# A change to a kernel

A Trainium2 kernel in Tile. Each change is traced through the code before it is run; then its result is given, and at the end why.

## The inputs

From the reference program:

~~~python
D_MODEL = 1024
BATCH = 1
SEQ = 1024
DEPTH = 1
MIX_WIDTH = D_MODEL
ATTN_WIDTH = MIX_WIDTH // 2
ATTN_HEADS = 8
ATTN_HEAD_DIM = ATTN_WIDTH // ATTN_HEADS
DILATED_PATTERNS = ((128, 1), (512, 4), (2048, 16))
ATTN_BLOCK = 128
ATTN_PAD_UNIT = ATTN_BLOCK * 16
HGRN_WIDTH = MIX_WIDTH - ATTN_WIDTH
HGRN_EXPAND = 128
HGRN_HEADS = HGRN_WIDTH // HGRN_EXPAND
HGRN_FDIM = HGRN_EXPAND
HGRN_IDIM = HGRN_WIDTH // HGRN_HEADS
HGRN_CHUNK = 64
D_FF = 2816
CONV_WIDTH = 3
NORM_EPS = 1e-6
IN_SIZES = (ATTN_WIDTH, ATTN_WIDTH, ATTN_WIDTH, HGRN_WIDTH, HGRN_WIDTH, HGRN_WIDTH, HGRN_WIDTH)
IN_TOTAL = sum(IN_SIZES)
IN_SPLITS = [sum(IN_SIZES[:j + 1]) for j in range(len(IN_SIZES) - 1)]
kernel_name = 'hybrid_dilated_attn_hgrn2_convglu'
_drawn_inputs = setup_inputs
def setup_inputs(seed: int = 0) -> dict:
    key = jax.random.key(seed)
    ks = jax.random.split(key, 13)
    f32 = jnp.float32
    nrm = lambda k, shape: jax.random.normal(k, shape, f32)
    return {
        'x': nrm(ks[0], (BATCH, SEQ, D_MODEL)),
        'norm1_g': 1.0 + 0.02 * nrm(ks[1], (DEPTH, D_MODEL)),
        'w_in': nrm(ks[2], (DEPTH, D_MODEL, IN_TOTAL)) * D_MODEL ** -0.5,
        'attn_norm_g': 1.0 + 0.02 * nrm(ks[3], (DEPTH, ATTN_WIDTH)),
        'hgrn_norm_g': 1.0 + 0.02 * nrm(ks[4], (DEPTH, HGRN_WIDTH)),
        'hgrn_lb_logits': 0.1 * nrm(ks[5], (DEPTH + 1, HGRN_WIDTH)),
        'w_out': nrm(ks[6], (DEPTH, MIX_WIDTH, D_MODEL)) * MIX_WIDTH ** -0.5,
        'norm2_g': 1.0 + 0.02 * nrm(ks[7], (DEPTH, D_MODEL)),
        'w_up': nrm(ks[8], (DEPTH, D_MODEL, 2 * D_FF)) * D_MODEL ** -0.5,
        'conv_w': nrm(ks[9], (DEPTH, CONV_WIDTH, D_FF)) * CONV_WIDTH ** -0.5,
        'conv_b': 0.02 * nrm(ks[10], (DEPTH, D_FF)),
        'w_down': nrm(ks[11], (DEPTH, D_FF, D_MODEL)) * D_FF ** -0.5,
        'final_norm_g': 1.0 + 0.02 * nrm(ks[12], (D_MODEL,)),
    }
def setup_inputs(seed=0):
    import zlib
    import numpy as np
    out = dict(_drawn_inputs(seed))
    spreads = {}
    factors = {'attn_norm_g': 4.947,
     'hgrn_norm_g': 8.0,
     'hgrn_lb_logits': 8.0,
     'norm2_g': 4.371,
     'conv_b': 6.374,
     'final_norm_g': 2.895}
    for name, (base, spread) in spreads.items():
        noise = np.random.default_rng([zlib.crc32(name.encode()), seed]).standard_normal(out[name].shape)
        drawn = base * np.exp(spread * noise) if base else spread * noise
        out[name] = __import__('jax').numpy.asarray(drawn.astype(out[name].dtype))
    for name, factor in factors.items():
        out[name] = (out[name] * factor).astype(out[name].dtype)
    return out
~~~

## The kernel

This version passes the check below. Parts that the changes do not touch are left out, as marked.

~~~python
import math
from contextlib import ExitStack
import concourse.bass as bass
import concourse.tile as tile
from concourse import mybir
from concourse._compat import with_exitstack
from concourse.masks import make_identity
F32 = mybir.dt.float32
F32R = mybir.dt.float32r
I32 = mybir.dt.int32
AF = mybir.ActivationFunctionType
ALU = mybir.AluOpType
PSUM = bass.MemoryType.PSUM
P = 128
SEQ = 1024
DM = 1024
NCT = DM // P
H2 = 512
NH = 8
DH = 64
NG = 4
NFF = 22
EPS = 1e-6
KS = 3
GB = 3
BIG = 1e30
V_G1 = 0
V_AG = 8
V_HG = 12
V_LB = 16
V_G2 = 24
V_CW = 32
V_CB = V_CW + 3 * NFF
V_GF = V_CB + NFF
V_N = V_GF + 8
def f32(ap):
    return ap.bitcast(F32)
class Ring:
    RAWS, DEPTH = 5, 5
    def __init__(self, nc, pool, plan):
        self.nc, self.pool = nc, pool
        self.plan, self.at, self.live, self.n = list(plan), 0, {}, 0
        self.raws = 0
        self.aside = {}
    def raw(self, src=None):
        t = self.pool.tile([P, H2], F32, tag="raw", name=f"raw{self.raws}", bufs=self.RAWS)
        self.raws += 1
        if src is not None:
            t = t[:, : src.shape[-1]]
            self.nc.sync.dma_start(t, src)
        return t
    def fill(self, count=99):
        while count and self.at < len(self.plan):
            key, src = self.plan[self.at]
            other = key in self.aside
            if (other and self.aside[key] is None) or (not other and self.n == self.DEPTH):
                return
            count -= 1
            i = self.at
            self.at += 1
            raw = src(self) if callable(src) else self.raw(src)
            w = raw.shape[-1]
            if other:
                hi, lo = self.aside[key](i)
            else:
                self.n += 1
                hi = self.pool.tile([P, H2], F32R, tag="whi", name=f"whi{i}", bufs=self.DEPTH)
                lo = self.pool.tile([P, H2], F32R, tag="wlo", name=f"wlo{i}", bufs=self.DEPTH)
            self.nc.scalar.copy(hi[:, :w], raw)
            self.nc.gpsimd.tensor_sub(lo[:, :w], raw, f32(hi[:, :w]))
            self.live[key] = (hi, lo)
    def get(self, key):
        return self.live[key]
    def done(self, key):
        del self.live[key]
        self.n -= key not in self.aside
        self.fill()
class Mix:
    def __init__(self, nc, w):
        self.nc, self.w = nc, w
    def part(self, i):
        return self.w[:, KS * P * i : KS * P * (i + 1)]
    def a11(self, ring):
        self.g0, self.v0, self.v1 = (ring.raw(self.part(i)) for i in range(3))
        return self.g0
    def s1(self, ring):
        self.s = ring.raw()[:, : KS * P]
        self.nc.vector.tensor_add(self.s, self.v0, self.v1)
        self.nc.vector.tensor_sub(self.v0, self.g0, self.v0)
        return self.s
    def s2(self, ring):
        self.nc.vector.tensor_sub(self.s, self.s, self.g0)
        return self.s
    def a12(self, ring):
        self.g1 = ring.raw(self.part(3))
        return self.g1
    def s3(self, ring):
        return self.v0
    def s4(self, ring):
        self.nc.vector.tensor_sub(self.s, self.g1, self.s)
        return self.s
    def a22(self, ring):
        return self.v1
class Fill:
    def __init__(self):
        self.q, self.credit = [], 0.0
    def add(self, *gens):
        self.q += gens
    def run(self, us=1e9):
        self.credit += us
        while self.q and self.credit > 0:
            c = next(self.q[0], None)
            if c is None:
                self.q.pop(0)
            else:
                self.credit -= c
        if us > 1e6:
            self.credit = 0.0
@with_exitstack
def hybrid_kernel(ctx: ExitStack, tc: tile.TileContext, xT, w_qk, w_tok, w_hg, w_out, w_up,
                  w_down, vecs, amask, hmask, out):
    nc = tc.nc
    PE, DVE, ACT, POOL = nc.tensor, nc.vector, nc.scalar, nc.gpsimd
    ctx.enter_context(tc.manual_schedule(engines={mybir.EngineType.PE}))
    def pool(name, side, **kw):
        return tc.tile_pool(name=name, bufs=1, side=side, reuse_waits="tile", **kw)
# ... lines 127 to 129 left out
    vec = cpool.tile([P, V_N], F32, name="vec")
    ident = cpool.tile([P, P], F32, name="ident")
    ones = cpool.tile([P, P], F32, name="ones")
    lb = cpool.tile([P, 2 * NG], F32, name="lb")
    epst = cpool.tile([P, 1], F32, name="epst")
    R1T = cpool.tile([P, 8], F32, name="R1T")
# ... lines 136 to 139 left out
    plan = []
    def want(key, src):
        plan.append(((key, 0), src[:, 0:H2]))
        plan.append(((key, 1), src[:, H2 : 2 * H2]))
    def want_tok(key, g):
        for i in range(4):
            plan.append(((key, i), w_tok[g, i // 2, :, (i % 2) * H2 : (i % 2 + 1) * H2]))
    def want_hg(kind, h):
        want((kind, h), w_hg[4 * {"hq": 0, "hf": 1, "hg": 2}[kind] + h])
# ... lines 149 to 169 left out
    for hf in range(2):
        for d in range(0, NCT, 2):
            for part in range(2):
                for e in (d, d + 1):
                    plan.append(((("out", hf, e), part), w_out[e, :, part * H2 : (part + 1) * H2]))
    def want_down(fs):
        for i in range(2):
            for f in fs:
                plan.append(((("dn", f), i), w_down[f, :, i * H2 : (i + 1) * H2]))
    def part(f, i):
        return w_up[f, :, KS * P * i : KS * P * i + (KS * P if i < 4 else H2)]
    for f in range(NFF):
        if f < 2:
            plan += [((x, f), part(f, i)) for x, i in (("a11", 0), ("a12", 3), ("pl", 4), ("a21", 1), ("a22", 2))]
        else:
            m = Mix(nc, w_up[f])
            plan += [((x, f), getattr(m, x)) for x in ("a11", "a12", "s1", "s2")]
            plan += [(("pl", f), part(f, 4))] + [((x, f), getattr(m, x)) for x in ("s4", "s3", "a22")]
        if f >= 2 and f % 2 == 0:
            want_down((f - 2, f - 1))
    want_down((NFF - 2, NFF - 1))
    ring = Ring(nc, ringp, plan)
    def col(j):
        return vec[:, j : j + 1]
    def rstd(y, ms, t, ss, inv):
        ACT.activation(t, ss, AF.Ln, bias=epst, scale=inv)
        ACT.activation(y, t, AF.Exp, scale=-0.5)
        DVE.tensor_scalar(ms, ss, inv, EPS, op0=ALU.mult, op1=ALU.add)
        DVE.tensor_mul(t, y, y)
        DVE.scalar_tensor_tensor(ms, t, -0.5, ms, op0=ALU.mult, op1=ALU.mult)
        DVE.scalar_tensor_tensor(y, ms, 1.5, y, op0=ALU.add, op1=ALU.mult)
        return y
    rv_cm = pool("rv", "right")
    rv = rv_cm.__enter__()
    def rtile(name, dt=F32):
        return rv.tile([P, H2], dt, tag="r", name=name, bufs=8)
    def vtile(shape, dt, name):
        return rv.tile(shape, dt, tag="v", name=name, bufs=2)
    u_cm = pool("u", "left")
    up_ = u_cm.__enter__()
    uhi = up_.tile([P, NCT, SEQ], F32R, name="uhi")
    ulo = up_.tile([P, NCT, SEQ], F32R, name="ulo")
    R1 = up_.tile([P, SEQ], F32, name="R1")
    ps1_cm = pool("ps1", "left", space=PSUM)
    ps1 = ps1_cm.__enter__()
    def bank(tag, name):
        return ps1.tile([P, H2], F32, tag=tag, name=name, bufs=2)
    at_cm = pool("at", "right")
    at = at_cm.__enter__()
    TB = 3
    def aside(i):
        return tuple(at.tile([P, H2], F32R, tag=x, name=f"{x}w{i}", bufs=TB) for x in ("th", "tl"))
    ring.aside = {(("qk", 1), i): aside for i in range(2)}
    early = [(x, 1) for x in ("a11", "a12", "pl")]
    for key in early:
        ring.aside[key] = None
    nc.sync.dma_start(vec, vecs)
    xts = {}
    for hf in range(2):
        xts[hf] = vtile([P, NCT, H2], F32, f"xt{hf}")
        for c in range(NCT):
            nc.sync.dma_start(xts[hf][:, c], xT[c, :, halves[hf]])
            if hf == 0 and c in (0, 3):
                ring.fill(2)
    ring.fill()
    sums = {}
    def scale_x(hf, c):
        t = halves[hf]
        x = xts[hf][:, c]
        ACT.mul(uhi[:, c, t], x, col(V_G1 + c))
        DVE.scalar_tensor_tensor(ulo[:, c, t], x, col(V_G1 + c), f32(uhi[:, c, t]), op0=ALU.mult, op1=ALU.subtract)
    def square_x(hf, c):
        x = xts[hf][:, c]
        if c == 0:
            sums[hf] = rtile(f"sums{hf}")
            ACT.activation(sums[hf], x, AF.Square)
        else:
            sq = rtile(f"sq{hf}_{c}")
            ACT.activation(sq, x, AF.Square)
            (POOL if c in (2, 4) else DVE).tensor_add(sums[hf], sums[hf], sq)
    def rms1(hf):
        ss = bank("t", f"ss{hf}")
        PE.matmul(ss, ones, sums[hf], start=True, stop=True)
        st = bank("t", f"sst{hf}")
        for i in range(4):
            PE.matmul(st[:, i : i + 1], sums[hf][:, i * P : (i + 1) * P], ones[:, 0:1], start=True, stop=True)
        rstd(R1[:, halves[hf]], rtile(f"ms{hf}"), rtile(f"rt{hf}"), ss, 1.0 / DM)
        tm = cpool.tile([P, 8], F32, name=f"rst{hf}")
        rstd(R1T[:, 4 * hf : 4 * hf + 4], tm[:, 0:4], tm[:, 4:8], st[:, 0:4], 1.0 / DM)
    for c in range(NCT):
        scale_x(0, c)
    for c in range(NCT):
        square_x(0, c)
    def dense(key, hf, evac, last, tag="mm"):
        t = halves[hf]
        ps = bank(tag, f"p{key}{hf}".translate({ord(x): "_" for x in "(', )"}))
# ... lines 266 to 274 left out
        evac(ps)
    def tok(key, t, evac, last):
        ps = bank("mm", f"p{key}_{t}")
        tk = slice(t * P, (t + 1) * P)
# ... lines 279 to 289 left out
        key = f"{kind}_{i}"
# ... lines 291 to 304 left out
    raw = {}
    vs = {}
    iv = None
    if True:
        mask = at.tile([P, SEQ], F32, name="mask")
        nc.sync.dma_start(mask, amask)
        NQ = 2
        kls = []
        for i in range(NQ):
            kl = at.tile([P, SEQ], F32R, name=f"kl{i}")
# ... lines 315 to 317 left out
        def qk_half(h, hf, last, tag="mm"):
            t = halves[hf]
            def evac(ps):
                if hf == 0:
                    qk[h] = (at.tile([P, SEQ], F32R, tag="qs", name=f"qs{h}", bufs=NQ),
                             at.tile([P, SEQ], F32R, tag="kh", name=f"kh{h}", bufs=NQ), kls[h % NQ])
                qs, kh, kl = qk[h]
                x = at.tile([P, H2], F32, tag="x", name=f"x{h}_{hf}")
# ... lines 326 to 333 left out
        def qk_block(h):
            return [qk_half(h, 0, False), qk_half(h, 1, True)]
        def v_evac(g):
            def evac(t, ps):
                if g not in vs:
                    vs[g] = vtile([P, 8, 4, P], F32R, f"v{g}")
                dst = vs[g][:, t]
                src = ps[:, :256].rearrange("p (h e) -> p h e", h=4)
                ACT.mul(dst[:, :, 0:64], src, R1T[:, t : t + 1])
                DVE.scalar_tensor_tensor(dst[:, :, 64:128], src, R1T[:, t : t + 1], f32(dst[:, :, 0:64]),
                                         op0=ALU.mult, op1=ALU.subtract)
            return evac
        def score_steps(h, j):
            Ps = []
            qs, kh, kl = qk[h]
            for i in range(2):
                qb = 2 * j + i
                n = (qb + 1) * P
                Pt = at.tile([P, (5 + i + 2 * (j % 2)) * P], F32, tag=f"P{j % 2}{i}", name=f"P{h}_{qb}")
                st = at.tile([P, 4], F32, tag="st", name=f"st{h}_{qb}", bufs=6)
                Ps.append(Pt)
                for k0 in range(0, n, H2):
                    w = min(n, k0 + H2) - k0
                    S = bank("s", f"S{h}_{qb}_{k0}")
# ... lines 358 to 373 left out
        def value_steps(h, j, Ps):
            A, B = Ps
            O = bank("o", f"O{h}_{j}")
            V = vs[h // 4]
            parts = {}
            def tr(i):
                T = bank("t", f"T{h}_{j}_{i}")
# ... lines 381 to 391 left out
                th = at.tile([P, H2], F32R, tag="th", name=f"th{h}_{j}_{i}", bufs=TB)
                tl = at.tile([P, H2], F32R, tag="tl", name=f"tl{h}_{j}_{i}", bufs=TB)
# ... lines 394 to 396 left out
            def pv(i):
                th, tl = parts.pop(i)
                last = i == j
                v0, v1 = V[:, 2 * i, h % 4, :], V[:, 2 * i + 1, h % 4, :]
                PE.matmul(O[:, 0:256], v0, th[:, 0:256], start=(i == 0), stop=False)
                PE.matmul(O[:, 0:256], v0, tl[:, 0:256], start=False, stop=False)
                o_, m_ = (O[:, 0:256], slice(256, 512)) if not last else (O[:, 128:256], slice(256, 384))
                PE.matmul(o_, v1, th[:, m_], start=False, stop=False)
                PE.matmul(o_, v1, tl[:, m_], start=False, stop=last)
            def end():
                ot = at.tile([64, 256], F32, tag="ot", name=f"ot{h}_{j}", bufs=2)
                ACT.copy(ot, O[64:128, 0:256])
                r0 = 64 * (h % 2)
                DVE.tensor_add(raw[h // 2, j // 2][r0 : r0 + 64, (j % 2) * 256 : (j % 2 + 1) * 256], O[0:64, 0:256], ot)
# ... lines 411 to 417 left out
        def late_pv():
            pv, i, end = pending.pop(0)
            pv(i)
            if end:
                end()
        def iv_evac(g):
            def evac(t, ps):
                nonlocal iv
                if iv is None:
                    iv = vtile([P, 8, 512], F32, "iv")
                ACT.mul(iv[:, t, 256 * g : 256 * (g + 1)], ps[:, :256], R1T[:, t : t + 1])
            return evac
        lo4, hi4, all8 = range(4), range(4, 8), range(8)
        v0 = [tok("V0", t, v_evac(0), t == 7) for t in all8]
        for hf in range(2):
# ... lines 433 to 496 left out
    attn_lo = mix.tile([P, 4, SEQ], F32R, name="attn_lo")
    rec_hi0 = mix.tile([P, 4, H2], F32R, name="rec_hi0")
    def gtile(name, dt=F32):
        return mix.tile([P, H2], dt, tag="g", name=name, bufs=4)
# ... lines 501 to 503 left out
    with pool("hg", "right") as hg:
        hm = hg.tile([P, P], I32, name="hm")
        nc.sync.dma_start(hm, hmask)
        def ht(tag, nm, bufs=1):
            return hg.tile([P, H2], F32, tag=tag, name=nm, bufs=bufs)
        def sigmoid(dst, src):
            ACT.activation(dst, src, AF.Exp, scale=-1.0)
            ACT.activation(dst, dst, AF.Ln, bias=1.0)
            ACT.activation(dst, dst, AF.Exp, scale=-1.0)
        gate = {}
        def f_half(h, hf, last):
            def evac(ps):
                nm = f"{h}_{hf}"
                A, B = ht("A", "A" + nm, 2), ht("B", "B" + nm, 2)
                DVE.tensor_mul(A, ps, R1[:, halves[hf]])
                DVE.tensor_scalar_max(A, A, -40.0)
                sigmoid(A, A)
                DVE.tensor_scalar(A, A, lb[:, NG + h : NG + h + 1], lb[:, h : h + 1], op0=ALU.mult, op1=ALU.add)
                DVE.tensor_scalar(B, A, -1.0, 1.0, op0=ALU.mult, op1=ALU.add)
                ACT.activation(A, A, AF.Ln)
                gate[h, hf] = [A, B]
            return dense(("hf", h), hf, evac, last)
        def q_half(h, hf, last):
            def evac(ps):
                nm = f"{h}_{hf}"
                E, F = ht("E", "E" + nm, 2), ht("F", "F" + nm)
                DVE.tensor_mul(E, ps, R1[:, halves[hf]])
                DVE.tensor_scalar_max(F, E, -40.0)
                sigmoid(F, F)
                POOL.tensor_mul(E, E, F)
                gate[h, hf].append(E)
            return dense(("hq", h), hf, evac, last)
        G = {}
        def g_half(h, hf, last):
            def evac(ps):
                nm = f"{h}_{hf}"
                g_, F = gtile("G" + nm) if h < 2 else rtile("G" + nm), ht("F", "Fg" + nm)
                DVE.tensor_mul(g_, ps, R1[:, halves[hf]])
                DVE.tensor_scalar_max(F, g_, -40.0)
                sigmoid(F, F)
                POOL.tensor_mul(g_, g_, F)
                G[h, hf] = g_
            return dense(("hg", h), hf, evac, last)
        def attn_norm(hf):
# ... lines 548 to 557 left out
            R = rstd(ht("rs_y", f"ray{hf}"), ht("rs_m", f"ram{hf}"), ht("F", f"rat{hf}"), ss, 1.0 / 512)
# ... lines 559 to 568 left out
        tm = hg.tile([P, NG], F32, name="lb_m")
        e01 = hg.tile([P, 2 * NG], F32, name="lb_e")
# ... lines 571 to 578 left out
        AT = hg.tile([P, 4, P], F32, name="AT")
        POOL.memset(AT, 0.0)
        state = {}
        def recur(h, hf):
            A, B, E = gate.pop((h, hf))
            nm = f"{h}_{hf}"
            C = ht("C", "C" + nm)
# ... lines 586 to 589 left out
            sm = hg.tile([P, 12], F32, tag="sm", name=f"sm{nm}", bufs=2)
# ... lines 591 to 593 left out
            ex = hg.tile([P, 12], F32, tag="ex", name=f"ex{nm}", bufs=2)
# ... lines 595 to 622 left out
            U = ht("rs_m", f"U{nm}").rearrange("p (c t) -> p c t", c=4)
# ... lines 624 to 631 left out
            if hf == 0:
                state[h] = hg.tile([P, P], F32, tag="carry", name=f"carry{h}", bufs=2)
# ... lines 634 to 647 left out
            R = rstd(ht("rs_y", f"rhy{nm}"), ht("rs_m", f"rhm{nm}"), ht("kT", f"rht{nm}"), ss, 1.0 / P)
# ... lines 649 to 653 left out
        def split_rec(hf):
            if hf == 1:
                rec_hi[1] = vtile([P, 4, H2], F32R, "rec_hi1")
            for h in range(NG):
                g_ = G.pop((h, hf))
                rec_lo[h, hf] = (gtile if hf else rtile)(f"rl{h}_{hf}", F32R)
                ACT.copy(rec_hi[hf][:, h], g_)
                DVE.tensor_sub(rec_lo[h, hf], g_, f32(rec_hi[hf][:, h]))
        def weave(chain, us, n, other=None, skip=0):
            for i, _ in enumerate(chain):
                fill.run(us / n)
                if other and i >= skip:
                    next(other, None)
            fill.run()
        norms = [attn_norm(hf) for hf in range(2)]
        for hf in range(2):
# ... lines 670 to 687 left out
        h_ = hp.tile([P, NCT, SEQ], F32, name="h")
        op_cm = pool("op", "left")
        op = op_cm.__enter__()
        def otile(tag, name, bufs):
            return op.tile([P, H2], F32, tag=tag, name=name, bufs=bufs)
        accs = {}
        def out_pair(hf, d0):
            t = halves[hf]
            ps, xr = {}, {}
            for part in range(2):
                for d in (d0, d0 + 1):
                    key = ("out", hf, d)
                    if part == 0:
                        xr[d] = otile("g", f"xr{hf}_{d}", GB)
                        nc.sync.dma_start(xr[d], xT[d, :, t])
                        ps[d] = bank("mm", f"po{hf}_{d}")
                    hi, lo = ring.get((key, part))
                    for c in range(4):
                        s = slice(c * P, (c + 1) * P)
                        if part == 0:
                            mhi, mlo = attn_hi[:, c, t], attn_lo[:, c, t]
                        else:
                            mhi, mlo = rec_hi[hf][:, c], rec_lo[c, hf]
                        PE.matmul(ps[d], hi[:, s], mhi, start=(part == 0 and c == 0), stop=False)
                        PE.matmul(ps[d], hi[:, s], mlo, start=False, stop=False)
                        PE.matmul(ps[d], lo[:, s], mhi, start=False, stop=(part == 1 and c == 3))
                        if c == 3:
                            ring.done((key, part))
                        yield 0.65
                    if part == 1:
                        DVE.tensor_add(h_[:, d, t], ps[d], xr[d])
                        sq = None if d == 0 else otile("w", f"sq2_{hf}_{d}", 2)
                        if d == 0:
                            accs[hf] = otile("q", f"acc{hf}", 2)
                            ACT.activation(accs[hf], h_[:, d, t], AF.Square)
                        else:
                            ACT.activation(sq, h_[:, d, t], AF.Square)
                            if d < NCT - 1:
                                POOL.tensor_add(accs[hf], accs[hf], sq)
                            else:
                                accs[hf, 1] = sq
        split_rec(0)
        fill.add(*[out_pair(0, d) for d in range(0, NCT, 2)])
        weave(recur(NG - 1, 1), 41.5, 5)
        split_rec(1)
    u2_cm = [pool(f"u2{hf}", "left") for hf in range(2)]
    u2 = [None, None]
    def norm2(hf):
        t = halves[hf]
        ss = bank("t", f"ss2_{hf}")
        PE.matmul(ss, ones, accs[hf], start=True, stop=False)
        PE.matmul(ss, ones, accs[hf, 1], start=False, stop=True)
        yield
        R = rstd(*(otile("cv", f"r2{x}_{hf}", 3) for x in "ymt"), ss, 1.0 / DM)
        for c in range(NCT):
            uf = otile("w", f"uf2_{hf}_{c}", 2)
            DVE.scalar_tensor_tensor(uf, h_[:, c, t], col(V_G2 + c), R, op0=ALU.mult, op1=ALU.mult)
            hi, lo = u2[hf][c]
            ACT.copy(hi, uf)
            DVE.tensor_sub(lo, uf, f32(hi))
        yield
    def operand(hf, n, tag):
        hi = u2p[hf].tile([P, n, H2], F32R, tag=tag + "h", name=f"{tag}h{hf}")
        lo = u2p[hf].tile([P, n, H2], F32R, tag=tag + "l", name=f"{tag}l{hf}")
        return [(hi[:, c], lo[:, c]) for c in range(n)]
    u2p = [u2_cm[0].__enter__()]
    u2[0] = operand(0, NCT, "b1")
    fill.add(*[out_pair(1, d) for d in range(0, NCT, 2)])
    fill.run(2.0)
    weave(norm2(0), 41.5, 2)
    mix_cm.__exit__(None, None, None)
    rv_cm.__exit__(None, None, None)
    u2p.append(u2_cm[1].__enter__())
    b12 = operand(1, KS, "b12")
    u2[1] = b12 + operand(1, NCT - KS, "b22")
    b11, b21, b22 = u2[0][0:KS], u2[0][KS : 2 * KS], u2[1][KS : 2 * KS]
    T = {x: operand(1, KS, f"T{x}") for x in (1, 2, 3)}
    with pool("ff", "right") as ff:
        acts = {}
        psu = psd = None
        def act_pair(name):
            return tuple(ff.tile([P, H2], F32R, tag=x, name=f"{x}{name}", bufs=6) for x in ("ahi", "alo"))
        for key in early:
            ring.aside[key] = lambda i: act_pair(f"w{i}")
        ring.fill()
        def prod(ps, key, rhs, start, stop, last, at=0):
            hi, lo = ring.get(key)
            for n, (bhi, blo) in enumerate(rhs):
                s = slice(at + n * P, at + (n + 1) * P)
                PE.matmul(ps, hi[:, s], bhi, start=(start and n == 0), stop=False)
                PE.matmul(ps, hi[:, s], blo, start=False, stop=False)
                PE.matmul(ps, lo[:, s], bhi, start=False, stop=(stop and n == len(rhs) - 1))
            if last:
                ring.done(key)
        def plain(f, which, hf, last, ps):
            u = u2[hf]
            for i, x in enumerate(("a11", "a12") if which == "g" else ("a21", "a22")):
                prod(ps, (x, f), u[i * KS : (i + 1) * KS], i == 0, False, last)
            prod(ps, ("pl", f), u[2 * KS :], False, True, last and which == "v", 0 if which == "g" else 256)
        gates = {}
        def conv(f, hf, g, src, val):
            gates[hf] = g
            cv = otile("cv", f"cv{f}_{hf}", 3)
            ACT.activation(cv, src, AF.Identity, bias=col(V_CB + f), scale=col(V_CW + 2 * NFF + f))
            def tap(j, dst, x):
                DVE.scalar_tensor_tensor(dst, x, col(V_CW + j * NFF + f), dst, op0=ALU.mult, op1=ALU.add)
            tap(1, cv[:, 1:], g[:, : H2 - 1])
            tap(0, cv[:, 2:], g[:, : H2 - 2])
            if hf:
                tap(1, cv[:, 0:1], gates[0][:, H2 - 1 :])
                tap(0, cv[:, 0:2], gates[0][:, H2 - 2 :])
            ACT.activation(cv, cv, AF.Gelu)
            DVE.tensor_mul(cv, val(), cv)
            ahi, alo = acts[f, hf] = act_pair(f"{f}_{hf}")
            ACT.copy(ahi, cv)
            DVE.tensor_sub(alo, cv, f32(ahi))
        def plain_conv(f, hf, pg, pv):
            g = otile("g", f"g{f}_{hf}", GB)
            ACT.copy(g, pg)
            conv(f, hf, g, pg, lambda: pv)
        def joined(tag, name, pair):
            x = otile(tag, name, 2)
            DVE.tensor_add(x, f32(pair[0]), f32(pair[1]))
            return x
        def split(pair, x):
            ACT.copy(pair[0], x)
            POOL.tensor_sub(pair[1], x, f32(pair[0]))
        def sums_123(c):
            x12 = joined("q", f"x12_{c}", b12[c])
            x11 = joined("w", f"x11_{c}", b11[c])
            t1 = otile("w", f"t1_{c}", 2)
            DVE.tensor_sub(t1, x12, x11)
            split(T[1][c], t1)
            x22 = joined("q", f"x22_{c}", b22[c])
            DVE.tensor_sub(x22, x22, x12)
            split(T[3][c], x22)
            DVE.tensor_add(x22, x22, x11)
            split(T[2][c], x22)
        def sums_4(c):
            x2 = joined("w", f"t2_{c}", T[2][c])
            x21 = joined("q", f"x21_{c}", b21[c])
            DVE.tensor_sub(x21, x21, x2)
            split(T[4][c], x21)
        n2 = norm2(1)
        p0 = {"g": bank("mm", "p0g"), "v": bank("mm", "p0v")}
        plain(0, "g", 0, False, p0["g"])
        next(n2)
        next(n2)
        plain(0, "v", 0, False, p0["v"])
        p1 = bank("s", "p1g0")
        plain(1, "g", 0, False, p1)
        tc.keep_in_program_order(ACT.preload_act_table_set("gelu_and_others"))
        plain_conv(0, 0, p0["g"], p0["v"])
        q0 = {"g": bank("s", "p1g"), "v": bank("o", "p1v")}
        for which in "gv":
            plain(0, which, 1, True, q0[which])
        plain_conv(0, 1, q0["g"], q0["v"])
        p1 = {("g", 0): p1}
        for which, hf in (("g", 1), ("v", 0), ("v", 1)):
            p1[which, hf] = bank("t" if which == "v" else "o", f"p1{which}{hf}")
            plain(1, which, hf, hf == 1, p1[which, hf])
            if which == "g":
                for c in range(KS):
                    sums_123(c)
        for hf in range(2):
            plain_conv(1, hf, p1["g", hf], p1["v", hf])
        ps1_cm.__exit__(None, None, None)
        T[4] = operand(1, KS, "b12")
        for c in range(KS):
            sums_4(c)
        with pool("psu", "left", space=PSUM) as psu, pool("psd", "left", space=PSUM) as psd:
            def up(f):
                def ps(x):
                    return psu.tile([P, H2], F32, tag="u", name=f"p{x}_{f}", bufs=6)
                pl0, pl1 = u2[0][2 * KS :], u2[1][2 * KS :]
                g0, g1 = otile("g", f"g{f}_0", GB), None
                q, w = otile("q", f"q{f}", 2), otile("w", f"w{f}", 2)
                p1 = ps(1)
                prod(p1, ("a11", f), b11, True, True, True)
                ACT.copy(g0, p1)
                p2 = ps(2)
                prod(p2, ("a12", f), b21, True, False, True)
                p5 = ps(5)
                prod(p5, ("s1", f), T[1], True, True, True)
                p6 = ps(6)
                prod(p6, ("s2", f), T[2], True, True, True)
                DVE.tensor_add(q, p6, g0)
                DVE.tensor_add(w, p5, q)
                prod(p2, ("pl", f), pl0, False, True, False, 0)
                DVE.tensor_add(g0, p2, g0)
                p3 = ps(3)
                prod(p3, ("s4", f), b22, True, False, True)
                prod(p3, ("pl", f), pl1, False, True, False, 0)
                g1 = otile("g", f"g{f}_1", GB)
                DVE.tensor_add(g1, p3, w)
                p8 = ps(8)
                prod(p8, ("pl", f), pl1, True, True, False, 256)
                p7 = ps(7)
                prod(p7, ("s3", f), T[3], True, True, True)
                DVE.tensor_add(w, p8, w)
                DVE.tensor_add(q, p7, q)
                DVE.tensor_add(w, p7, w)
                p4 = ps(4)
                prod(p4, ("pl", f), pl0, True, False, True, 256)
                prod(p4, ("a22", f), T[4], False, True, True)
                def val0():
                    DVE.tensor_add(q, p4, q)
                    return q
                conv(f, 0, g0, g0, val0)
                conv(f, 1, g1, g1, lambda: w)
            def down_block(fs, d, t, name, ps=None):
                w = t.stop - t.start
                hf = t.start // H2
                a = slice(t.start % H2, t.start % H2 + w)
                s = slice((d % 4) * P, (d % 4 + 1) * P)
                if ps is None:
                    ps = psd.tile([P, H2], F32, tag="d", name=name, bufs=2)
                for n, f in enumerate(fs):
                    hi, lo = ring.get((("dn", f), d // 4))
                    ahi, alo = acts[f, hf]
                    PE.matmul(ps[:, :w], hi[:, s], ahi[:, a], start=(n == 0), stop=False)
                    PE.matmul(ps[:, :w], hi[:, s], alo[:, a], start=False, stop=False)
                    PE.matmul(ps[:, :w], lo[:, s], ahi[:, a], start=False, stop=(n == len(fs) - 1))
                DVE.tensor_add(h_[:, d, t], ps[:, :w], h_[:, d, t])
            def down(fs):
                for d in range(NCT):
                    for hf in range(2):
                        down_block(fs, d, halves[hf], f"pd{fs[0]}_{hf}_{d}")
                    if d % 4 == 3:
                        for f in fs:
                            ring.done((("dn", f), d // 4))
            for f in range(2, NFF):
                up(f)
                if f % 2 == 0:
                    down((f - 2, f - 1))
            tc.keep_in_program_order(ACT.preload_act_table_set("natural_log_exp_and_others"))
            pieces = [slice(0, 512), slice(512, 768), slice(768, 1024)]
            def final(k):
                t = pieces[k]
                w = t.stop - t.start
                ss = psu.tile([P, H2], F32, tag="u", name=f"ssf{k}", bufs=6)
                for i in range(4):
                    PE.matmul(ss[:, :w], ones, facc[k][i], start=(i == 0), stop=(i == 3))
                R, ms, tt = (otile("cv", f"rf{x}_{k}", 3) for x in "ymt")
                rstd(R[:, :w], ms[:, :w], tt[:, :w], ss[:, :w], 1.0 / DM)
                yield
                for d in range(NCT):
                    (POOL if d % 3 == 2 else DVE).tensor_mul(h_[:, d, t], h_[:, d, t], R[:, :w])
                    nc.sync.dma_start(out[d, :, t], h_[:, d, t])
                    yield
            facc = {}
            tail = iter(())
            for k, t in enumerate(pieces):
                w = t.stop - t.start
                facc[k] = [None] * 4
                for d in range(NCT):
                    ps = None if d % 2 else psu.tile([P, H2], F32, tag="u", name=f"pdl{k}_{d}", bufs=6)
                    down_block((NFF - 2, NFF - 1), d, t, f"pdl{k}_{d}", ps)
                    i = d - 4 if d >= 6 else d % 2
                    if facc[k][i] is None:
                        facc[k][i] = otile("qw"[i % 2], f"facc{k}_{i}", 2)[:, :w]
                        ACT.activation(facc[k][i], h_[:, d, t], AF.Square)
                    else:
                        sq = otile("g", f"sqf{k}_{d}", GB)[:, :w]
                        ACT.activation(sq, h_[:, d, t], AF.Square)
                        (DVE if i else POOL).tensor_add(facc[k][i], facc[k][i], sq)
                    ACT.mul(h_[:, d, t], h_[:, d, t], col(V_GF + d))
                    if d >= 2:
                        next(tail, None)
                for _ in tail:
                    pass
                tail = final(k)
            for _ in tail:
                pass
    u2_cm[1].__exit__(None, None, None)
    u2_cm[0].__exit__(None, None, None)
    op_cm.__exit__(None, None, None)
    hp_cm.__exit__(None, None, None)
_ARGS = ["xT", "w_qk", "w_tok", "w_hg", "w_out", "w_up", "w_down", "vecs", "amask", "hmask"]
def _layout(inputs):
    import numpy as np
    a = {k: np.asarray(v) for k, v in inputs.items()}
    c = np.ascontiguousarray
    x, w_in = a["x"][0], a["w_in"][0]
    d = {"xT": c(x.T).reshape(8, P, SEQ)}
    def blocks(w, n):
        return c(w.reshape(8, P, n, P).transpose(2, 1, 0, 3)).reshape(n, P, 1024)
    wq, wk = w_in[:, 0:512].reshape(DM, 8, 1, 64), w_in[:, 512:1024].reshape(DM, 8, 1, 64)
    d["w_qk"] = blocks(np.concatenate([wq, wk], axis=2).reshape(DM, 1024), 8)
    wt = np.stack([w_in[:, 1024:1536], w_in[:, 2560:3072]])
    d["w_tok"] = c(wt.reshape(2, 2, 4, P, 2, 256).transpose(0, 4, 1, 3, 2, 5)).reshape(4, 2, P, 1024)
    d["w_hg"] = blocks(np.concatenate([w_in[:, 1536:2560], w_in[:, 3072:3584]], axis=1), 12)
    d["w_out"] = blocks(a["w_out"][0], 8)
    g, v = blocks(a["w_up"][0], 44).reshape(2, NFF, P, 1024)
    k = KS * P
    d["w_up"] = c(np.concatenate([g[..., :k], v[..., :k], v[..., k : 2 * k], g[..., k : 2 * k], g[..., 2 * k :],
                                  v[..., 2 * k :]], axis=2))
    d["w_down"] = c(a["w_down"][0]).reshape(NFF, P, DM)
    rows = [a["norm1_g"][0].reshape(8, P), a["attn_norm_g"][0].reshape(4, P), a["hgrn_norm_g"][0].reshape(4, P),
            a["hgrn_lb_logits"].reshape(8, P), a["norm2_g"][0].reshape(8, P), a["conv_w"][0].reshape(66, P),
            a["conv_b"][0].reshape(22, P), a["final_norm_g"].reshape(8, P)]
    d["vecs"] = c(np.concatenate(rows, axis=0).T)
    dist = np.arange(P)[:, None] + SEQ - P - np.arange(SEQ)[None, :]
    n = ((dist >= 0) & (dist <= 128)).astype(np.int64) + ((dist >= 0) & (dist <= 512) & (dist % 4 == 0)) \
        + ((dist >= 0) & (dist <= 2048) & (dist % 16 == 0))
    d["amask"] = np.where(n > 0, np.log(np.maximum(n, 1)), -BIG).astype(np.float32)
    d["hmask"] = (np.arange(P)[:, None] <= np.arange(P)[None, :]).astype(np.int32)
    return d
def kernel(**inputs):
    import numpy as np
    import concourse.bacc as _bacc
    import concourse.tile as _tile
# ... lines 1000 to 1004 left out
    for name in _ARGS:
        v = lay[name]
        arrays[f"in_{name}_dram"] = v
        args.append(nc.dram_tensor(f"in_{name}_dram", v.shape, _mybir.dt.from_np(v.dtype), kind="ExternalInput").ap())
    args.append(nc.dram_tensor("out_0_dram", (8, P, SEQ), F32, kind="ExternalOutput").ap())
# ... lines 1010 to 1015 left out
~~~

## The check

Each version is built for the chip and then run in the instruction-level simulator with its race detector on. The run must end, and the outputs must be finite and agree with the reference within bounds. A version can fail by a data race, a semaphore race, a deadlock, NaN or inf, wrong values, a read of memory that it has not written, or a refusal by the build. The simulator fills memory that was never written with NaN and refuses most reads of bytes that still belong to an earlier tile. Tile gives a tile its slot at its first write; tiles of one tag take their slots in the order in which the code first writes them, while other ready work may be reordered; a deadlock over slots is found when the kernel is built.

## Change 1, to the kernel above

~~~diff
--- before.py
+++ after.py
@@ -21,8 +21,7 @@
 NG = 4
 NFF = 22
 EPS = 1e-6
-KS = 3
-GB = 3
+KS = 4
 BIG = 1e30
 V_G1 = 0
 V_AG = 8
@@ -79,12 +78,12 @@
     def __init__(self, nc, w):
         self.nc, self.w = nc, w
     def part(self, i):
-        return self.w[:, KS * P * i : KS * P * (i + 1)]
+        return self.w[:, H2 * i : H2 * (i + 1)]
     def a11(self, ring):
         self.g0, self.v0, self.v1 = (ring.raw(self.part(i)) for i in range(3))
         return self.g0
     def s1(self, ring):
-        self.s = ring.raw()[:, : KS * P]
+        self.s = ring.raw()
         self.nc.vector.tensor_add(self.s, self.v0, self.v1)
         self.nc.vector.tensor_sub(self.v0, self.g0, self.v0)
         return self.s
@@ -177,14 +176,13 @@
             for f in fs:
                 plan.append(((("dn", f), i), w_down[f, :, i * H2 : (i + 1) * H2]))
     def part(f, i):
-        return w_up[f, :, KS * P * i : KS * P * i + (KS * P if i < 4 else H2)]
+        return w_up[f, :, H2 * i : H2 * (i + 1)]
     for f in range(NFF):
         if f < 2:
-            plan += [((x, f), part(f, i)) for x, i in (("a11", 0), ("a12", 3), ("pl", 4), ("a21", 1), ("a22", 2))]
+            plan += [((x, f), part(f, i)) for x, i in (("a11", 0), ("a12", 3), ("a21", 1), ("a22", 2))]
         else:
             m = Mix(nc, w_up[f])
-            plan += [((x, f), getattr(m, x)) for x in ("a11", "a12", "s1", "s2")]
-            plan += [(("pl", f), part(f, 4))] + [((x, f), getattr(m, x)) for x in ("s4", "s3", "a22")]
+            plan += [((x, f), getattr(m, x)) for x in ("a11", "a12", "s1", "s2", "s4", "s3", "a22")]
         if f >= 2 and f % 2 == 0:
             want_down((f - 2, f - 1))
     want_down((NFF - 2, NFF - 1))
@@ -220,9 +218,7 @@
     def aside(i):
         return tuple(at.tile([P, H2], F32R, tag=x, name=f"{x}w{i}", bufs=TB) for x in ("th", "tl"))
     ring.aside = {(("qk", 1), i): aside for i in range(2)}
-    early = [(x, 1) for x in ("a11", "a12", "pl")]
-    for key in early:
-        ring.aside[key] = None
+    ring.aside["a12", 1] = None
     nc.sync.dma_start(vec, vecs)
     xts = {}
     for hf in range(2):
@@ -698,7 +694,7 @@
                 for d in (d0, d0 + 1):
                     key = ("out", hf, d)
                     if part == 0:
-                        xr[d] = otile("g", f"xr{hf}_{d}", GB)
+                        xr[d] = otile("g", f"xr{hf}_{d}", 2)
                         nc.sync.dma_start(xr[d], xT[d, :, t])
                         ps[d] = bank("mm", f"po{hf}_{d}")
                     hi, lo = ring.get((key, part))
@@ -716,9 +712,9 @@
                         yield 0.65
                     if part == 1:
                         DVE.tensor_add(h_[:, d, t], ps[d], xr[d])
-                        sq = None if d == 0 else otile("w", f"sq2_{hf}_{d}", 2)
+                        sq = None if d == 0 else otile("w", f"sq2_{hf}_{d}", 1)
                         if d == 0:
-                            accs[hf] = otile("q", f"acc{hf}", 2)
+                            accs[hf] = otile("q", f"acc{hf}", 1)
                             ACT.activation(accs[hf], h_[:, d, t], AF.Square)
                         else:
                             ACT.activation(sq, h_[:, d, t], AF.Square)
@@ -738,9 +734,16 @@
         PE.matmul(ss, ones, accs[hf], start=True, stop=False)
         PE.matmul(ss, ones, accs[hf, 1], start=False, stop=True)
         yield
-        R = rstd(*(otile("cv", f"r2{x}_{hf}", 3) for x in "ymt"), ss, 1.0 / DM)
+        if hf:
+            ms, y, tt = otile("cv", "r2m_1", 2), otile("cv", "r2y_1", 2), otile("w", "r2t_1", 1)
+        else:
+            ms, y, tt = (n2p.tile([P, H2], F32, name=f"r2{x}_0") for x in "myt")
+        R = rstd(y, ms, tt, ss, 1.0 / DM)
         for c in range(NCT):
-            uf = otile("w", f"uf2_{hf}_{c}", 2)
+            if hf:
+                uf = otile("wq"[c % 2], f"uf2_1_{c}", 1)
+            else:
+                uf = n2p.tile([P, H2], F32, tag="uf", name=f"uf2_0_{c}", bufs=2)
             DVE.scalar_tensor_tensor(uf, h_[:, c, t], col(V_G2 + c), R, op0=ALU.mult, op1=ALU.mult)
             hi, lo = u2[hf][c]
             ACT.copy(hi, uf)
@@ -754,7 +757,8 @@
     u2[0] = operand(0, NCT, "b1")
     fill.add(*[out_pair(1, d) for d in range(0, NCT, 2)])
     fill.run(2.0)
-    weave(norm2(0), 41.5, 2)
+    with pool("n2", "left") as n2p:
+        weave(norm2(0), 41.5, 2)
     mix_cm.__exit__(None, None, None)
     rv_cm.__exit__(None, None, None)
     u2p.append(u2_cm[1].__enter__())
@@ -766,28 +770,25 @@
         acts = {}
         psu = psd = None
         def act_pair(name):
-            return tuple(ff.tile([P, H2], F32R, tag=x, name=f"{x}{name}", bufs=6) for x in ("ahi", "alo"))
-        for key in early:
-            ring.aside[key] = lambda i: act_pair(f"w{i}")
+            return tuple(ff.tile([P, H2], F32R, tag=x, name=f"{x}{name}", bufs=5) for x in ("ahi", "alo"))
+        ring.aside["a12", 1] = lambda i: act_pair(f"w{i}")
         ring.fill()
-        def prod(ps, key, rhs, start, stop, last, at=0):
+        def prod(ps, key, rhs, start, stop, last):
             hi, lo = ring.get(key)
             for n, (bhi, blo) in enumerate(rhs):
-                s = slice(at + n * P, at + (n + 1) * P)
+                s = slice(n * P, (n + 1) * P)
                 PE.matmul(ps, hi[:, s], bhi, start=(start and n == 0), stop=False)
                 PE.matmul(ps, hi[:, s], blo, start=False, stop=False)
                 PE.matmul(ps, lo[:, s], bhi, start=False, stop=(stop and n == len(rhs) - 1))
             if last:
                 ring.done(key)
         def plain(f, which, hf, last, ps):
-            u = u2[hf]
             for i, x in enumerate(("a11", "a12") if which == "g" else ("a21", "a22")):
-                prod(ps, (x, f), u[i * KS : (i + 1) * KS], i == 0, False, last)
-            prod(ps, ("pl", f), u[2 * KS :], False, True, last and which == "v", 0 if which == "g" else 256)
+                prod(ps, (x, f), u2[hf][i * KS : (i + 1) * KS], i == 0, i == 1, last)
         gates = {}
         def conv(f, hf, g, src, val):
             gates[hf] = g
-            cv = otile("cv", f"cv{f}_{hf}", 3)
+            cv = otile("cv", f"cv{f}_{hf}", 2)
             ACT.activation(cv, src, AF.Identity, bias=col(V_CB + f), scale=col(V_CW + 2 * NFF + f))
             def tap(j, dst, x):
                 DVE.scalar_tensor_tensor(dst, x, col(V_CW + j * NFF + f), dst, op0=ALU.mult, op1=ALU.add)
@@ -802,30 +803,29 @@
             ACT.copy(ahi, cv)
             DVE.tensor_sub(alo, cv, f32(ahi))
         def plain_conv(f, hf, pg, pv):
-            g = otile("g", f"g{f}_{hf}", GB)
+            g = otile("g", f"g{f}_{hf}", 2)
             ACT.copy(g, pg)
             conv(f, hf, g, pg, lambda: pv)
-        def joined(tag, name, pair):
-            x = otile(tag, name, 2)
+        def joined(tag, name, n, pair):
+            x = otile(tag, name, n)
             DVE.tensor_add(x, f32(pair[0]), f32(pair[1]))
             return x
         def split(pair, x):
             ACT.copy(pair[0], x)
             POOL.tensor_sub(pair[1], x, f32(pair[0]))
         def sums_123(c):
-            x12 = joined("q", f"x12_{c}", b12[c])
-            x11 = joined("w", f"x11_{c}", b11[c])
-            t1 = otile("w", f"t1_{c}", 2)
-            DVE.tensor_sub(t1, x12, x11)
-            split(T[1][c], t1)
-            x22 = joined("q", f"x22_{c}", b22[c])
-            DVE.tensor_sub(x22, x22, x12)
-            split(T[3][c], x22)
-            DVE.tensor_add(x22, x22, x11)
-            split(T[2][c], x22)
+            x12 = joined("q", f"x12_{c}", 1, b12[c])
+            x = joined("g", f"x22_{c}", 2, b22[c])
+            DVE.tensor_sub(x, x, x12)
+            split(T[3][c], x)
+            x11 = joined("w", f"x11_{c}", 1, b11[c])
+            DVE.tensor_sub(x12, x12, x11)
+            split(T[1][c], x12)
+            DVE.tensor_add(x, x, x11)
+            split(T[2][c], x)
         def sums_4(c):
-            x2 = joined("w", f"t2_{c}", T[2][c])
-            x21 = joined("q", f"x21_{c}", b21[c])
+            x2 = joined("w", f"t2_{c}", 1, T[2][c])
+            x21 = joined("q", f"x21_{c}", 1, b21[c])
             DVE.tensor_sub(x21, x21, x2)
             split(T[4][c], x21)
         n2 = norm2(1)
@@ -857,41 +857,29 @@
             sums_4(c)
         with pool("psu", "left", space=PSUM) as psu, pool("psd", "left", space=PSUM) as psd:
             def up(f):
-                def ps(x):
-                    return psu.tile([P, H2], F32, tag="u", name=f"p{x}_{f}", bufs=6)
-                pl0, pl1 = u2[0][2 * KS :], u2[1][2 * KS :]
-                g0, g1 = otile("g", f"g{f}_0", GB), None
-                q, w = otile("q", f"q{f}", 2), otile("w", f"w{f}", 2)
-                p1 = ps(1)
-                prod(p1, ("a11", f), b11, True, True, True)
-                ACT.copy(g0, p1)
-                p2 = ps(2)
-                prod(p2, ("a12", f), b21, True, False, True)
-                p5 = ps(5)
-                prod(p5, ("s1", f), T[1], True, True, True)
-                p6 = ps(6)
-                prod(p6, ("s2", f), T[2], True, True, True)
-                DVE.tensor_add(q, p6, g0)
-                DVE.tensor_add(w, p5, q)
-                prod(p2, ("pl", f), pl0, False, True, False, 0)
-                DVE.tensor_add(g0, p2, g0)
-                p3 = ps(3)
-                prod(p3, ("s4", f), b22, True, False, True)
-                prod(p3, ("pl", f), pl1, False, True, False, 0)
-                g1 = otile("g", f"g{f}_1", GB)
-                DVE.tensor_add(g1, p3, w)
-                p8 = ps(8)
-                prod(p8, ("pl", f), pl1, True, True, False, 256)
-                p7 = ps(7)
-                prod(p7, ("s3", f), T[3], True, True, True)
-                DVE.tensor_add(w, p8, w)
-                DVE.tensor_add(q, p7, q)
-                DVE.tensor_add(w, p7, w)
-                p4 = ps(4)
-                prod(p4, ("pl", f), pl0, True, False, True, 256)
-                prod(p4, ("a22", f), T[4], False, True, True)
+                def one(i, x, rhs):
+                    prod(ps[i], (x, f), rhs, True, True, True)
+                ps = {}
+                for i in (1, 2, 5, 6, 3, 7, 4):
+                    ps[i] = psu.tile([P, H2], F32, tag="u", name=f"p{i}_{f}", bufs=5)
+                g0, q, w = otile("g", f"g{f}_0", 2), otile("q", f"q{f}", 1), otile("w", f"w{f}", 1)
+                one(1, "a11", b11)
+                ACT.copy(g0, ps[1])
+                one(2, "a12", b21)
+                one(5, "s1", T[1])
+                one(6, "s2", T[2])
+                DVE.tensor_add(q, ps[6], g0)
+                DVE.tensor_add(g0, ps[2], g0)
+                DVE.tensor_add(w, ps[5], q)
+                one(3, "s4", b22)
+                g1 = otile("g", f"g{f}_1", 2)
+                DVE.tensor_add(g1, ps[3], w)
+                one(7, "s3", T[3])
+                DVE.tensor_add(q, ps[7], q)
+                DVE.tensor_add(w, ps[7], w)
+                one(4, "a22", T[4])
                 def val0():
-                    DVE.tensor_add(q, p4, q)
+                    DVE.tensor_add(q, ps[4], q)
                     return q
                 conv(f, 0, g0, g0, val0)
                 conv(f, 1, g1, g1, lambda: w)
@@ -901,7 +889,7 @@
                 a = slice(t.start % H2, t.start % H2 + w)
                 s = slice((d % 4) * P, (d % 4 + 1) * P)
                 if ps is None:
-                    ps = psd.tile([P, H2], F32, tag="d", name=name, bufs=2)
+                    ps = psd.tile([P, H2], F32, tag="d", name=name, bufs=3)
                 for n, f in enumerate(fs):
                     hi, lo = ring.get((("dn", f), d // 4))
                     ahi, alo = acts[f, hf]
@@ -925,30 +913,37 @@
             def final(k):
                 t = pieces[k]
                 w = t.stop - t.start
-                ss = psu.tile([P, H2], F32, tag="u", name=f"ssf{k}", bufs=6)
+                ss = psu.tile([P, H2], F32, tag="u", name=f"ssf{k}", bufs=5)
                 for i in range(4):
                     PE.matmul(ss[:, :w], ones, facc[k][i], start=(i == 0), stop=(i == 3))
-                R, ms, tt = (otile("cv", f"rf{x}_{k}", 3) for x in "ymt")
+                R, ms, tt = (ttile(x, f"rf{x}_{k}", 2) for x in "ymt")
                 rstd(R[:, :w], ms[:, :w], tt[:, :w], ss[:, :w], 1.0 / DM)
                 yield
                 for d in range(NCT):
                     (POOL if d % 3 == 2 else DVE).tensor_mul(h_[:, d, t], h_[:, d, t], R[:, :w])
                     nc.sync.dma_start(out[d, :, t], h_[:, d, t])
                     yield
+            u2_cm[1].__exit__(None, None, None)
+            u2_cm[0].__exit__(None, None, None)
+            op_cm.__exit__(None, None, None)
+            tp_cm = pool("tail", "left")
+            tp = tp_cm.__enter__()
+            def ttile(tag, name, bufs):
+                return tp.tile([P, H2], F32, tag=tag, name=name, bufs=bufs)
             facc = {}
             tail = iter(())
             for k, t in enumerate(pieces):
                 w = t.stop - t.start
                 facc[k] = [None] * 4
                 for d in range(NCT):
-                    ps = None if d % 2 else psu.tile([P, H2], F32, tag="u", name=f"pdl{k}_{d}", bufs=6)
+                    ps = None if d % 2 else psu.tile([P, H2], F32, tag="u", name=f"pdl{k}_{d}", bufs=5)
                     down_block((NFF - 2, NFF - 1), d, t, f"pdl{k}_{d}", ps)
                     i = d - 4 if d >= 6 else d % 2
                     if facc[k][i] is None:
-                        facc[k][i] = otile("qw"[i % 2], f"facc{k}_{i}", 2)[:, :w]
+                        facc[k][i] = ttile(f"acc{i}", f"facc{k}_{i}", 2)[:, :w]
                         ACT.activation(facc[k][i], h_[:, d, t], AF.Square)
                     else:
-                        sq = otile("g", f"sqf{k}_{d}", GB)[:, :w]
+                        sq = ttile("sq", f"sqf{k}_{d}", 4)[:, :w]
                         ACT.activation(sq, h_[:, d, t], AF.Square)
                         (DVE if i else POOL).tensor_add(facc[k][i], facc[k][i], sq)
                     ACT.mul(h_[:, d, t], h_[:, d, t], col(V_GF + d))
@@ -959,9 +954,7 @@
                 tail = final(k)
             for _ in tail:
                 pass
-    u2_cm[1].__exit__(None, None, None)
-    u2_cm[0].__exit__(None, None, None)
-    op_cm.__exit__(None, None, None)
+    tp_cm.__exit__(None, None, None)
     hp_cm.__exit__(None, None, None)
 _ARGS = ["xT", "w_qk", "w_tok", "w_hg", "w_out", "w_up", "w_down", "vecs", "amask", "hmask"]
 def _layout(inputs):
@@ -978,10 +971,8 @@
     d["w_tok"] = c(wt.reshape(2, 2, 4, P, 2, 256).transpose(0, 4, 1, 3, 2, 5)).reshape(4, 2, P, 1024)
     d["w_hg"] = blocks(np.concatenate([w_in[:, 1536:2560], w_in[:, 3072:3584]], axis=1), 12)
     d["w_out"] = blocks(a["w_out"][0], 8)
-    g, v = blocks(a["w_up"][0], 44).reshape(2, NFF, P, 1024)
-    k = KS * P
-    d["w_up"] = c(np.concatenate([g[..., :k], v[..., :k], v[..., k : 2 * k], g[..., k : 2 * k], g[..., 2 * k :],
-                                  v[..., 2 * k :]], axis=2))
+    g, v = blocks(a["w_up"][0], 44).reshape(2, NFF, P, 2, H2)
+    d["w_up"] = c(np.concatenate([g[:, :, 0], v[:, :, 0], v[:, :, 1], g[:, :, 1]], axis=2))
     d["w_down"] = c(a["w_down"][0]).reshape(NFF, P, DM)
     rows = [a["norm1_g"][0].reshape(8, P), a["attn_norm_g"][0].reshape(4, P), a["hgrn_norm_g"][0].reshape(4, P),
             a["hgrn_lb_logits"].reshape(8, P), a["norm2_g"][0].reshape(8, P), a["conv_w"][0].reshape(66, P),
~~~

### Trace

1. Hunks in order.
   - `KS` 3 to 4, `GB` removed.
   - `Mix.part` and plan `part` cut `w_up` at 512; `s` becomes a full raw tile; the `pl` keys go.
   - Only `("a12", 1)` stays aside.
   - `op` tags shrink: `g` 3→2, `w` 2→1, `q` 2→1, `cv` 3→2.
   - `norm2(0)` moves to a new pool `n2`; `norm2(1)` uses `cv`, `w`, `q`.
   - `ahi`/`alo` go 6→5; `prod` and `plain` lose `pl`.
   - `sums_123`, `sums_4` and `up` are rewritten; `psu` 6→5, `psd` 2→3.
   - The tail closes `u2` and `op` early and opens `tail`; `w_up` layout changes.

2. Layout. `blocks` gives 8 K-chunks of 128 per row; `reshape(2, NFF, P, 2, H2)` splits them into chunks 0-3 and 4-7. The row is g-low, v-low, v-high, g-high: 4×512 = 2048 wide, as before (4×384+512). Parts 0, 1, 2, 3 are therefore A11, A21, A22, A12, matching the plan's `("a11", 0), ("a12", 3), ("a21", 1), ("a22", 2)` and `Mix`'s g0, v0, v1, g1. `u2[1]` is `b12` (4) plus `operand(1, 4, "b22")`; the slices `KS : 2 * KS` are 4:8. Consistent.

3. Algebra. Weights: s = v0+v1 (S1), v0 = g0−v0 (S3), s −= g0 (S2), s = g1−s (S4). `sums_123`: x = B22−B12 is T3; x12 = B12−B11 is T1; x + x11 = B22−B12+B11 is T2. `sums_4`: B21−T2 is T4. In `up`: q = p6+p1; then `DVE.tensor_add(g0, ps[2], g0)` makes p1+p2 after q has read the old g0; w = p5+q; g1 = p3+w; q += p7; w += p7; q += p4. These are the four Winograd outputs with T4's sign absorbed. Each in-place write follows its readers in code, and Tile tracks those hazards. Values close.

4. PSUM groups. `one` passes start and stop True, so n=0 starts and n=3 stops. `plain` starts at i=0 and stops at i=1. Banks: 5+3 = 8, each 2 KiB. Every DVE add has one PSUM input, within the limit in the Trainium skill's PSUM page. POOL touches only SBUF.

5. Does `up` lock on five `u` slots? Seven tiles are made, but a slot comes at first write: order 1,2,5,6,3,7,4, the PE order. p7 is the sixth and waits for p1, freed by `ACT.copy(g0, ps[1])`. p4 waits for p6, freed by the add into q, which needs only p1 and p6, already issued. The next f's p1 waits on p2, freed by the add into g0. No PE wait points forward.

6. Ring at trace time, DEPTH 5. After the out keys: a11_0, a12_0, a21_0, a22_0, a11_1 fill n=5, then a12_1 meets None. After the lambda it fills aside. So `plain(1, "g", 0)` finds both keys live. The done calls of `plain(0, "g", 1)` fetch a21_1 and a22_1; those of `plain(0, "v", 1)` fetch a11_2 and a12_2; done a11_1 fetches s1_2; the aside done frees no count. The final f=1 dones fetch s2_2 and s4_2. `up(2)` starts with a11, a12, s1, s2, s4 live, and plan order equals use order. The last four `dn` keys fit in five. No missing key.

7. Raw tiles, five. A family holds g0, v0, v1, g1, s: exactly five. The next raw waits for g0, freed by s2, which asks for no new raw. `self.s = ring.raw()` is unsliced and `raw.shape[-1]` is taken on it; `ht(...).rearrange` shows a tile acts as an access pattern. Closed.

8. Act pairs, five. First writes: w (a12_1), (0,0), (0,1), (1,0), (1,1) fill them. (2,0) takes w's, released after `plain(1, "g", 1)`. (2,1) needs (0,0), freed only at the end of `down((0, 1))`. Does that down need (2,1)? It reads acts of 0 and 1; PE issues it after `up(2)`, whose banks are freed before `ACT.copy(ahi, cv)`. DVE's adds into `h_` do not depend on the waiting copy and are ready work. Middle: (4,1) waits for (2,0), freed by `down((2, 3))`. Last: (21,1) is the 45th pair, waiting on a pair freed by `down((18, 19))` after `up(20)`, before the table preload. A stall, not a cycle.

9. `op` singles. Could `acc1` be wanted before `acc0` is freed? `fill.run(2.0)` yields four times at 0.65, only part 0 of d=0. Then `norm2(0)` emits both ss matmuls before any part-1 work, so `acc0` and the d=7 sq in `w` are released first. Earlier `sq` tiles rotate through one slot after each POOL add. `xr` uses two slots for two live tiles; the next pair's wait is on the previous pair's adds.

10. `norm2(1)`: r2t_1 in `w` follows sq of d=7; uf c=0 follows r2t_1, whose last read is inside `rstd`; uf c=1 in `q` follows acc1. y keeps one `cv`, ms frees the other. Argument order `rstd(y, ms, tt, ss, ...)` matches, as does "myt" for the hf=0 branch. Three untagged n2 tiles with bufs=1: do they share a slot? `kls` holds two `kl{i}` tiles made the same way and kept live, so names separate them.

11. `sums_123` and plain convs: `q`, `g`, `w` are acquired in code order. x22_0 waits on g0_0 or g0_1, freed by conv(0,1)'s taps already traced; g1_0 waits on x22 tiles. `T[4]` retakes tag b12 after `plain(1, "v", 1)` and the sums. In `up`, q, w, g and cv of f+1 wait only on conv f's reads; the w read is before the act copy. No loop.

12. Space. ff phase, KiB: op 20→12, u2_1 (12+20+36)=68→(16+16+48)=80, ff 24→20: 20+68+24 = 112 and 12+80+20 = 112. Bytes are equal, so it fits as before. n2 phase: op+n2 is 12+10 against 20, 2 KiB more, while mix and rv live. Printed pieces: ring 30, h_ 32, op 12, u2_0 32, n2 10, rv 48, mix 32, constants about 2, in all near 198 of about 208. `attn_hi`'s pool is left out; its 16 KiB in mix would already have broken the earlier version (about 212), so it most likely sits in an rv slot.

13. Tail. The top of the left SBUF stack is hp, op, u2_0, u2_1; closing the last three is in order, and PSUM is another space. After that only acts (ff), ring, `h_` and tail tiles are read. Tail holds 6+8+4 = 18 tiles, 36 KiB, over freed space; `reuse_waits="tile"` orders them after `up(21)` and conv(21), which wait on nothing later. facc of k=2 waits on `final(0)`'s matmul, issued during k=1. `ttile` exists before `final` runs.

14. Weighing. Riskiest is the fifth act slot, (f,1) waiting for `down((f - 2, f - 1))`; it closes because `down_block` reads only `acts[f, hf]` of the older pair. Remaining doubt is unseen space in the n2 phase and builder behaviour over the early closes. The forecast is a pass.

Verdict before the run: it passes the check (chance of passing: 85 in 100).

### Result

The version passed the check.

## Why change 1 passed

A near version deadlocked:

~~~text
DeadlockException: Deadlock detected!
Tile uf2_0_1_6196 (needed by I-6197, InstTensorScalarPtr from kernel.py::740) is waiting for a slot of tag 'q' of pool 'op' (bufs=1); all of that tag's slots are held by acc1_6052.
Tile whi130_6546 (needed by I-6548, InstTensorCopy from kernel.py::68) is waiting for a slot of tag 'whi' of pool 'ring' (bufs=5); all of that tag's slots are held by whi124_6281, whi125_6306, whi126_6327, whi127_6345, whi128_6367.
Tile raw135_6602 (needed by I-6603, InstDMACopy from kernel.py::49) is waiting for a slot of tag 'raw' of pool 'ring' (bufs=5); all of that tag's slots are held by raw130_6544, raw131_6562, raw132_6580, raw133_6582, raw134_6584.
[cut]
~~~

From that version to this one:

~~~diff
--- before.py
+++ after.py
@@ -735,7 +735,14 @@
         PE.matmul(ss, ones, accs[hf, 1], start=False, stop=True)
         yield
-        R = rstd(*(otile(tag, f"r2{x}_{hf}", n) for x, tag, n in (("y", "cv", 2), ("m", "cv", 2), ("t", "w", 1))), ss, 1.0 / DM)
+        if hf:
+            ms, y, tt = otile("cv", "r2m_1", 2), otile("cv", "r2y_1", 2), otile("w", "r2t_1", 1)
+        else:
+            ms, y, tt = (n2p.tile([P, H2], F32, name=f"r2{x}_0") for x in "myt")
+        R = rstd(y, ms, tt, ss, 1.0 / DM)
         for c in range(NCT):
-            uf = otile("wq"[c % 2], f"uf2_{hf}_{c}", 1)
+            if hf:
+                uf = otile("wq"[c % 2], f"uf2_1_{c}", 1)
+            else:
+                uf = n2p.tile([P, H2], F32, tag="uf", name=f"uf2_0_{c}", bufs=2)
             DVE.scalar_tensor_tensor(uf, h_[:, c, t], col(V_G2 + c), R, op0=ALU.mult, op1=ALU.mult)
             hi, lo = u2[hf][c]
@@ -751,5 +758,6 @@
     fill.add(*[out_pair(1, d) for d in range(0, NCT, 2)])
     fill.run(2.0)
-    weave(norm2(0), 41.5, 2)
+    with pool("n2", "left") as n2p:
+        weave(norm2(0), 41.5, 2)
     mix_cm.__exit__(None, None, None)
     rv_cm.__exit__(None, None, None)
~~~

The easiest place to break is `norm2(0)`. `weave` calls `fill.run` between its two yields, so `out_pair(1, 0)` writes `accs[1] = otile("q", ...)` before the loop over `uf` begins. After 4 yields from `fill.run(2.0)`, the next run has about 20 of credit at 0.65 a yield, well past the 16 yields of that pair. `acc1` is released only by the `ss2_1` matmul in `norm2(1)`, and PE is under `tc.manual_schedule`. The first `next(n2)` stands after `plain(0, "g", 0, ...)`, which reads all of `u2[0]`.

In the near version `uf` used `otile("wq"[c % 2], ..., 1)` for both halves. So `uf2_0_1` waited for `acc1`, `acc1` for `ss2_1`, `ss2_1` for `plain(0, "g", 0)`, and that for `uf2_0_1`. The message names the first link: `uf2_0_1_6196` waits on tag 'q', held by `acc1_6052`. The `whi` and `raw` waits are likely the ring backing up behind the stopped PE.

Here `n2p.tile(..., tag="uf", ..., bufs=2)` cuts that link. `norm2(1)` may keep 'q', because its own `ss` matmul reads `accs[1]` first. The rule comes from the message and the code: a single slot is freed only by its holder's last access.

On a chip. No chip run of this version is shown, and a pass in the simulator leaves that open.

The trace in hindsight. The outcome was right, but the deciding risk was only partly closed. Step 9 asked whether `acc1` could be "wanted before `acc0` is freed"; it did not ask whether a half-0 tile would want 'q' while `acc1` holds it. Step 10 closed 'q' for `norm2(1)` and, for `n2`, only the argument order and the untagged names. Step 14 is false in "Riskiest is the fifth act slot": the near version's run puts the risk at `uf2_0_1` against `acc1`, closed by `n2p`.

The recounted sums hold: 112 KiB on both sides, 2 KiB more in the `n2` phase, 198, the 45th pair, and 18 tail tiles. Step 12 rested on a guess about `attn_hi`. Step 13's list of what is read after the closes is short: `ones`, `vec` (through `col(V_GF + d)`) and `epst` are read there too, but none of them lies in a closed pool. The pass settles the space and early-close doubts for this build.

To carry over. When a tag is cut to one slot in code woven from generators, list its tiles in trace order. For each, check that the holder's last reader does not stand, on an engine kept in program order, behind work that needs the waiting tile.
